# Hybrid transformer block: modulated norm, rotary attention, spatial gating and gated projections

A Trainium2 kernel in Tile, and a series of changes to it. Each change is traced through the code, then its result is given.

The kernel computes 2x2-blocked matrix products with seven products per block, so each pair of weight column tiles takes seven steps that accumulate in the PSUM banks `X`, `Y`, `Z` and `W`. Weights stream through `loads`, `sums` and `preps`: `want` fetches quadrants, forms their sums and splits each into a high and a low part in a `W` tile, up to three products ahead of the matmuls. Much of the rest, such as rotary embedding, layer norm, attention, stores and table loads, is hung on numbered steps by `later` and run by `do_hooks` before, in the middle of or after a step. The first `NFIRST` pairs run product by product so that the inputs `T[p]` can be built meanwhile. Tile derives the semaphores from the order in which the code is traced and gives each tile a slot of its tag at its first write.

## The inputs

The reference program's inputs, by name, type and shape:

~~~text
x: float32 [1, 2048, 1024]
c: float32 [1, 1024]
positions: int32 [1, 2048]
w_ada: float32 [1, 1024, 3072]
b_ada: float32 [1, 3072]
g_pre: float32 [1, 1024]
g_post: float32 [1, 1024]
w_in: float32 [1, 1024, 4864]
sinks: float32 [1, 8]
ln_v_g: float32 [1, 512]
ln_v_b: float32 [1, 512]
w_s: float32 [1, 4, 128, 128]
b_s: float32 [1, 4, 128]
w_proj_a: float32 [1, 512, 1024]
w_proj_b: float32 [1, 512, 1024]
w_out: float32 [1, 1024, 1024]
~~~

## The kernel

This version passes the check below. Parts that the changes do not touch are left out, as marked.

~~~python
import math
from contextlib import ExitStack
import concourse.bass as bass
import concourse.tile as tile
from concourse import mybir
from concourse._compat import with_exitstack
F32 = mybir.dt.float32
F32R = mybir.dt.float32r
I32 = mybir.dt.int32
AF = mybir.ActivationFunctionType
ALU = mybir.AluOpType
AX = mybir.AxisListType
P = 128
D = 1024
KT = D // P
SEQ = 2048
NG = 4
TG = 512
NS = 2
NT = 1024
NB = SEQ // P
NEG = -1e30
EPS = 1e-6
SM = 0.125
MAGIC = 12582912.0
NPAIR = 19
LA = 3
C_C, C_BSH, C_BSC, C_GPRE, C_LNG, C_LNB, C_INV, C_SGN = 0, 8, 16, 24, 32, 36, 40, 41
NCOL = 42
def _pieces(v, bits):
    hi = round(v * 2.0**bits) / 2.0**bits
    return hi, v - hi
TWO_PI = 2.0 * math.pi
D1 = math.remainder(2.0**22, TWO_PI)
D0 = math.remainder(2.0**12, TWO_PI)
D1A, D1B = _pieces(D1, 11)
D0A, D0B = _pieces(D0, 11)
P1, P2 = _pieces(TWO_PI, 11)
BANK = ("X", "W", "Y", "X", "Y", "Z", "Y")
FRESH = (True, True, False, False, False, False, False)
NFIRST = 4
NLAST = 2
@with_exitstack
def hybrid_block(ctx: ExitStack, tc: tile.TileContext, xt, x, wada, wgate, wI, wP, wO,
                 colc, rowc, bs, sinks, ws, pos, consts, mcp, out):
    nc = tc.nc
    act, dve, pool, pe, sp = nc.scalar, nc.vector, nc.gpsimd, nc.tensor, nc.sync
    cp = ctx.enter_context(tc.tile_pool(name="cp", bufs=1))
    wp = ctx.enter_context(tc.tile_pool(name="wp", bufs=1))
    sb = ctx.enter_context(tc.tile_pool(name="sb", bufs=1))
    mp = ctx.enter_context(tc.tile_pool(name="mp", bufs=3))
    pX = ctx.enter_context(tc.tile_pool(name="pX", bufs=1, space=bass.MemoryType.PSUM))
    pb = ctx.enter_context(tc.tile_pool(name="pb", bufs=2, space=bass.MemoryType.PSUM))
    pS = ctx.enter_context(tc.tile_pool(name="pS", bufs=1, space=bass.MemoryType.PSUM))
    uid = [0]
    def nm(s):
        uid[0] += 1
        return f"{s}_{uid[0]}"
    BUFS = {"T": 7, "W": 4, "raw": 8, "S": 4, "e": 6, "m": 4, "x": 10, "q": 5, "v": 1, "P": 2}
    def t2(tag, shape, dt=F32):
        return sb.tile(shape, dt, tag=tag, name=nm(tag), bufs=BUFS[tag])
    def w_new():
        t = wp.tile([P, 2 * 512], F32R, tag="W", name=nm("W"), bufs=BUFS["W"])
        return t.rearrange("p (a b) -> p a b", a=2)
    def T_new(dt=F32R):
        return sb.tile([P, 8 * 512], dt, tag="T", name=nm("T"), bufs=BUFS["T"])
    def flat(tag, dt=F32):
        return t2(tag, [P, 512], dt)
    def const(shape, name, dt=F32):
        return cp.tile(shape, dt, tag=name, name=name)
    def small(n, tag):
        return mp.tile([P, n], F32, tag=tag, name=nm(tag))
    def bank():
        return pb.tile([P, 512], F32, tag="b", name=nm("b"))
# ... lines 75 to 107 left out
    AS = const([P, 2 * KT], "AS")
    A, SH = AS[:, 0:KT], AS[:, KT : 2 * KT]
    DS = const([P, 16], "DS")[:, 0:4]
    wT = const([P, 4, P], "wT")
    Tt = const([P, 4, P], "Tt")
    BK = {b: pX.tile([P, 512], F32, tag=b, name=f"bank{b}") for b in "XYZW"}
    def pow_rstd(dst, src, scale, eps=EPS):
        n = src.shape[1]
        v = small(n, "pw")
# ... lines 117 to 136 left out
    taken, due = [0], []
    def low_now():
        while due:
            due.pop(0)()
    def fetch_to(k):
        while cur["load"] < len(loads) and loads[cur["load"]][0] <= min(k, cur["cap"]):
            loads[cur["load"]][1]()
            cur["load"] += 1
    def sum_to(n):
        while cur["sum"] < min(n, len(sums)):
            for f in sums[cur["sum"]]:
                f()
            cur["sum"] += 1
    def want(n):
        while cur["prep"] < min(n + 1, len(preps)):
            k = cur["prep"]
            fetch_to(k + 4)
            low_now()
            sum_to(k + 1)
            ready.append(w_of(preps[k]()))
            sum_to(k + 1 + cur["ahead"])
            fetch_to(k + 5)
            cur["prep"] += 1
    def w_get():
        n = taken[0]
        taken[0] += 1
        want(n + LA if n > NFIRST else NFIRST - 1)
        if n + LA >= len(preps):
            low_now()
        w = ready[n]
        ready[n] = None
        return w
# ... lines 169 to 173 left out
    hooks, slot = {}, [0]
    def later(n, f, post=False):
        hooks.setdefault((slot[0] + n, post), []).append(f)
    def do_hooks(post):
        for f in hooks.pop((slot[0], post), ()):
            f()
    def step(body):
        do_hooks(False)
        body()
        do_hooks(True)
        slot[0] += 1
    def fetch(env, key, src, tag="raw"):
        def f():
            r = flat(tag) if tag != "P" else t2("P", [P, 528])[:, 0:512]
            sp.dma_start(r if len(src.shape) == 2 else r.rearrange("p (a b) -> p a b", a=src.shape[1]), src)
            env[key] = r
        return f
    def combos(env, n, first):
        def keep(i, t):
            if n is not None:
                later(1, lambda: sp.dma_start(sS[n][i], t))
        second = sub if first else psub
        two = "A22" if first else "A11"
        def s1():
            env["S1"] = flat("S")
            (add if first else lambda o, a, b: psub(o, a, b, ALU.add))(env["S1"], env["A21"], env["A22"])
            keep(0, env["S1"])
        def s3():
            second(env["A21"], env["A11"], env["A21"])
            keep(2, env["A21"])
        def s2():
            env["S2"] = env[two]
            second(env["S2"], env["S1"], env["A11"])
            keep(1, env["S2"])
        def s4():
            low_now()
            second(env["A12"], env["A12"], env["S2"])
            keep(3, env["A12"])
        def last():
            return env["A22b"] if first else env["A22"]
        sums.extend([[], [s1], [s2], [], [s3], [s4], []] if first else [[s1, s3], [], [s2], [], [s4], [], []])
        preps.extend([lambda k=k: env[k] for k in ("A11", "S1", "S2", "A12", "A21", "A12")] + [last])
    def stream_fresh(quads, n=None):
        env, at = {}, len(preps)
        first = n is not None and n < NFIRST
        plan = [(0, "A11", "raw"), (1, "A21", "raw"), (1, "A22", ("P", "P", "x", "x")[n] if first else "raw"),
                (3, "A12", "S" if first else "raw")]
        if first:
            plan.append((6, "A22b", "raw"))
        for off, key, tag in plan:
            loads.append((at + off, fetch(env, key, quads[key[:3]], tag)))
        combos(env, n, first)
    def stream_stored(quads, n):
        env, at = {}, len(preps)
        srcs = (quads["A11"], sS[n][0], sS[n][1], quads["A12"], sS[n][2], sS[n][3], quads["A22"])
        for off, src in enumerate(srcs):
            loads.append((at + off, fetch(env, off, src)))
            preps.append(lambda off=off: env[off])
            sums.append([])
    def wI_quads(n):
        return {k: wI[n, i] for i, k in enumerate(("A11", "A12", "A21", "A22"))}
    def p_quads(n):
        return {f"A{f + 1}{k + 1}": wP[2 * n + f][:, :, 256 * k : 256 * (k + 1)].rearrange("a p c -> p a c")
                for f in range(2) for k in range(2)}
# ... lines 238 to 241 left out
    def by_product(m):
        lo = len(preps) - 7 * m
        for z in (preps, sums):
            z[lo:] = [z[lo + 7 * i + p] for p in range(7) for i in range(m)]
        mine = [(lo + ((k - lo) % 7) * m + (k - lo) // 7, f) for k, f in loads if k >= lo]
        loads[:] = [z for z in loads if z[0] < lo] + sorted(mine, key=lambda z: z[0])
    def presum(n, q):
        env = {}
        for key in ("A11", "A21", "A22", "A12"):
            fetch(env, key, q[key], "x")()
        def s13():
            env["S1"] = flat("S")
            psub(env["S1"], env["A21"], env["A22"], ALU.add)
            psub(env["A21"], env["A11"], env["A21"])
            store(2, sS[n][0], env["S1"])
            store(2, sS[n][2], env["A21"])
        def s2():
            psub(env["A11"], env["S1"], env["A11"])
            store(2, sS[n][1], env["A11"])
        def s4():
            psub(env["A12"], env["A12"], env["A11"])
            store(2, sS[n][3], env["A12"])
        later(3, s13)
        later(5, s2)
        later(6, s4)
    for n in range(NPAIR - NLAST):
        stream_fresh(wI_quads(n), n)
        if n == NFIRST - 1:
            by_product(NFIRST)
    for n in range(NPAIR - NLAST, NPAIR):
        stream_stored(wI_quads(n), n)
    by_product(NLAST)
    for n in range(NPAIR):
        stream_stored(wI_quads(n), n)
    by_product(NLAST)
    for n in range(2):
        stream_fresh(p_quads(n))
    for n in range(2, 4):
        stream_stored(p_quads(n), NPAIR + n - 2)
    by_product(2)
    for s in range(1, NS):
        for j in range(KT):
            for ab in range(2):
                env, at = {}, len(preps)
                loads.append((at, fetch(env, 0, wP[j, ab])))
                preps.append(lambda env=env: env[0])
                sums.append([])
    for s in range(NS):
        for i in range(4):
# ... lines 291 to 312 left out
    class Block:
        def __init__(self, banks, evac, tag="e"):
            self.b, self.evac, self.tag = banks, evac, tag
        def run(self, p, w, T):
            b = self.b
            mm3(b[BANK[p]], w, T[p], range(2), FRESH[p], False)
            do_hooks("mid")
            mm3(b[BANK[p]], w, T[p], range(2, 4), False, True)
            if p == 0:
                if b["W"] is not b["Y"]:
                    self.copy("Y", "X")
            elif p == 1:
                self.wsb = flat(self.tag)
                act.copy(self.wsb, b["W"])
                if b["W"] is b["Y"]:
                    self.copy("Y", "X")
            elif p == 2:
                if b["Z"] is not b["X"]:
                    self.copy("Z", "Y")
            elif p == 3:
                self.evac("11", b["X"], True)
                if b["Z"] is b["X"]:
                    self.copy("Z", "Y")
            elif p == 4:
                c = flat("e")
                add(c, b["Y"], self.wsb)
                self.evac("22", c, False)
            elif p == 5:
                add(self.wsb, b["Z"], self.wsb)
                self.evac("12", self.wsb, False)
            else:
                self.evac("21", b["Y"], True)
        def copy(self, to, of):
            act.copy(self.b[to], self.b[of])
    class Pair:
        def __init__(self, n, banks):
            self.n, self.b, self.two = n, banks, banks[0]["W"] is banks[0]["Y"]
            self.g = {}
        def gates(self, key):
            j, h = 2 * self.n + ft(key), half(key)
            tags = ("m" if key[0] == "1" else "S", "q")
            for ab in range(2):
                t = self.g[key, ab] = flat(tags[ab])
                sp.dma_start(t, g_s[8 * ab + j][h])
        def run(self, p, w, T):
# ... lines 358 to 396 left out
            else:
                self.out("21", [self.b[ab]["Y"] for ab in both])
        def copy(self, to, of):
            for ab in range(2):
                act.copy(self.b[ab][to], self.b[ab][of])
# ... lines 402 to 407 left out
    def two_banks(x, y):
        return {"X": x, "Z": x, "Y": y, "W": y}
    ET = mybir.EngineType
# ... lines 411 to 415 left out
    def silu_c():
        dve.scalar_tensor_tensor(out=cact, in0=th, scalar=1.0, in1=col[:, C_C : C_C + KT], op0=ALU.add, op1=ALU.mult)
        dve.tensor_scalar(out=cact, in0=cact, scalar1=0.5, scalar2=None, op0=ALU.mult)
    def warm(n, m=4):
        for _ in range(n):
            pe.matmul(BK["X"][:, 0 : m * P], ones, wide[:, 0:m, :], start=True, stop=True, skip_group_check=True)
    adaw = [[T_new(F32).rearrange("p (a b) -> p a b", a=4) for _ in range(2)] for _ in range(2)]
    rg = const([P, D], "rg")
    xh = [[None, None] for _ in range(KT)]
    for kt in range(4):
        xh[kt][1] = flat("q") if kt < 3 else ropew[:, 6, :]
# ... lines 427 to 429 left out
    for kt in range(4):
        xh[4 + kt][0] = flat("x")
    def x_load(h):
        for kt in range(KT):
            sp.dma_start(xh[kt][h], xt[0, kt][:, h * 512 : (h + 1) * 512])
    def ada_load(hf):
        for kk in range(KT):
            sp.dma_start(adaw[hf][kk // 4][:, kk % 4, :], wada[hf, kk])
    x_load(0)
    ada_load(0)
    fetch_to(2)
    x_load(1)
    cur["cap"] = NFIRST - 1
    fetch_to(NFIRST - 1)
    def rope_steps():
        a, n1, r, n0, s = (ropew[:, i, :] for i in range(5))
        def tsc(o, i, s1, op0, s2=None, op1=None):
            if op1 is None:
                dve.tensor_scalar(out=o, in0=i, scalar1=s1, scalar2=None, op0=op0)
            else:
                dve.tensor_scalar(out=o, in0=i, scalar1=s1, scalar2=s2, op0=op0, op1=op1)
        def stt(o, i, sc, i1):
            dve.scalar_tensor_tensor(out=o, in0=i, scalar=sc, in1=i1, op0=ALU.mult, op1=ALU.add)
        tsc(a, BK["Y"], col[:, C_INV : C_INV + 1], ALU.mult)
        yield
        tsc(n1, a, 2.0**-22, ALU.mult, MAGIC, ALU.add)
        yield
        tsc(n1, n1, -MAGIC, ALU.add)
        yield
        stt(r, n1, -(2.0**22), a)
        yield
        tsc(n0, r, 2.0**-12, ALU.mult, MAGIC, ALU.add)
        yield
        tsc(n0, n0, -MAGIC, ALU.add)
        yield
        stt(r, n0, -(2.0**12), r)
        yield
        tsc(a, r, MAGIC * 2.0**-11, ALU.add)
        yield
        tsc(a, a, -MAGIC * 2.0**-11, ALU.add)
        yield
        dve.tensor_tensor(out=r, in0=r, in1=a, op=ALU.subtract)
        yield
        stt(s, n1, D1A, a)
        yield
        stt(s, n0, D0A, s)
        yield
        stt(r, n1, D1B, r)
        yield
        stt(r, n0, D0B, r)
        yield
        dve.tensor_tensor(out=a, in0=s, in1=r, op=ALU.add)
        yield
        tsc(a, a, 1.0 / TWO_PI, ALU.mult, MAGIC, ALU.add)
        yield
        tsc(a, a, -MAGIC, ALU.add)
        yield
        stt(s, a, -P1, s)
        yield
        stt(r, a, -P2, r)
        yield
        dve.tensor_tensor(out=r, in0=s, in1=r, op=ALU.add)
        yield
        tsc(r, r, 3.1415925, ALU.min, -3.1415925, ALU.max)
        yield
        tsc(a, r, -1.0, ALU.mult)
        yield
        dve.tensor_tensor(out=a, in0=a, in1=r, op=ALU.max)
        yield
        tsc(a, a, -1.0, ALU.mult, math.pi / 2, ALU.add)
    def rope_out():
        for i, k in ((1, 2), (0, 0)):
            t = ropew[:, k, :]
            act.activation(out=t, in_=t, func=AF.Sin)
            sp.dma_start(cs_s[i], t)
    rope_it = rope_steps()
    def rope_do(n):
        for _ in range(n):
            next(rope_it, None)
    sq, rbs, rs0 = [None, None], [None, None], [None, None]
    sq_of = []
    def squares(h, kts, now=True):
        for kt in kts:
            if kt == 0:
                sq[h] = flat("e")
                act.activation(out=sq[h], in_=xh[kt][h], func=AF.Square)
            else:
                t = flat("m") if now or kt < 5 else flat("e")
                act.activation(out=t, in_=xh[kt][h], func=AF.Square)
                sq_of.append(t)
                if now:
                    square_sums(h)
    def square_sums(h):
        while sq_of:
            add(sq[h], sq[h], sq_of.pop(0))
# ... lines 525 to 532 left out
    def rstd_out(h, b):
        for i in range(4):
            pe.matmul(b[:, i * P : (i + 1) * P], rs0[h][:, i : i + 1].broadcast_to([P, P]), ident,
                      start=True, stop=True, skip_group_check=True)
        rbs[h] = flat("e")
        act.copy(rbs[h], b)
    def positions():
        f, pick = ropew[0:NG, 5, :], ropew[0:NG, 4, 0:P]
        one = pick.rearrange("p (g r) -> p g r", g=NG)
        pool.memset(pick, 1.0)
        for d in (1, -1):
            pool.affine_select(out=one, in_=one, pattern=[[-d, NG], [0, 32]], compare_op=ALU.is_ge, fill=0.0,
                               base=0, channel_multiplier=d)
        dve.tensor_copy(f, posi)
        pe.matmul(BK["Y"], pick, f, start=True, stop=True, skip_group_check=True)
    def scaled(kt, h):
        dve.scalar_tensor_tensor(out=xh[kt][h], in0=xh[kt][h], scalar=A[:, kt : kt + 1],
                                 in1=rbs[h], op0=ALU.mult, op1=ALU.mult)
    rows = {}
    def ada_row(hf, kks):
        if hf not in rows:
            rows[hf] = rows.get("bank") or bank()
        for kk in kks:
            for i in range(2):
                pe.matmul(rows[hf][64 * i : 64 * (i + 1), :], cact[:, kk : kk + 1].broadcast_to([P, 64]),
                          adaw[hf][kk // 4][:, kk % 4, i * 512 : (i + 1) * 512],
                          start=kk == 0, stop=kk == KT - 1, skip_group_check=True)
    def ada_rows_out(hf):
        rows[hf, "sb"] = flat("e")
        act.copy(rows[hf, "sb"], rows[hf])
    def ada_fin(hf):
        o = rows.get("bank") or bank()
        for kt in range(4):
            pe.matmul(o[:, 2 * kt : 2 * kt + 2], rows[hf, "sb"][:, kt * P : (kt + 1) * P], ident[:, 0:P:64],
                      start=True, stop=True, skip_group_check=True)
        o2 = o[:, 0:8].rearrange("p (n two) -> p two n", two=2)
        c4 = slice(4 * hf, 4 * hf + 4)
        def tt(dst, a, b, op):
            dve.tensor_tensor(out=dst, in0=a, in1=b, op=op)
        tt(A[:, c4], o2[:, 1], col[:, C_BSC + 4 * hf : C_BSC + 4 * hf + 4], ALU.add)
        dve.scalar_tensor_tensor(out=A[:, c4], in0=A[:, c4], scalar=1.0, in1=col[:, C_GPRE + 4 * hf : C_GPRE + 4 * hf + 4],
                                 op0=ALU.add, op1=ALU.mult)
        tt(SH[:, c4], o2[:, 0], col[:, C_BSH + 4 * hf : C_BSH + 4 * hf + 4], ALU.add)
        if hf:
            tt(DS, SH[:, 4:8], SH[:, 0:4], ALU.subtract)
    T = [None] * 7
# ... lines 579 to 607 left out
    def t_part(p, i):
        if i < 4:
            t_y(p, i)
        if 1 <= i < 5:
            t_d(p, i - 1)
            t_hi(p, i - 1)
        if i >= 2:
            t_lo(p, i - 2)
    T[0], T[1] = t_new(), t_new()
    warm(2)
    positions()
    rope_do(5)
    squares(0, range(2))
    tanh_c()
    squares(0, range(2, KT))
    silu_c()
    rope_do(2)
    warm(6)
    rstd(0, BK["Z"])
    ada_row(0, range(0, 2))
    rstd_out(0, BK["W"])
    rope_do(13)
    ada_row(0, range(2, 8))
    want(1)
    low_now()
    ada_load(1)
    cur["cap"] = 3 * NFIRST - 1
    ada_rows_out(0)
    warm(1, 2)
    ada_fin(0)
    warm(3)
    squares(1, range(0, 2), False)
    for i in range(6):
        t_part(0, i)
        if i == 2:
            want(2)
        elif i == 4:
            low_now()
        squares(1, range(i + 2, i + 3), False)
    want(NFIRST - 1)
    square_sums(1)
    low_now()
    rope_do(26)
    rope_out()
    ropet = {}
    def load_rope(s):
        for h in range(2):
            g = 2 * s + h
            for i, key in enumerate("cs"):
                t = flat("m")
                for r in range(4):
                    at = 64 * (r // 2) + r % 2
                    sp.dma_start(t[at : at + 64 : 2, :] if at < 64 else t[at:P:2, :], cs_s[i][32 * g : 32 * (g + 1), :])
                if key == "s":
                    later(3, lambda t=t: act.activation(out=t, in_=t, func=AF.Copy, scale=col[:, C_SGN : C_SGN + 1]))
                ropet[key, h] = t
    def setup_sgu():
        sp.dma_start(wT, ws)
        sp.dma_start(Tt.rearrange("p g t -> p (g t)"), bs.broadcast_to([P, 512]))
        def mask():
            pool.affine_select(out=wT, in_=wT, pattern=[[0, 4], [1, P]], compare_op=ALU.is_ge, fill=0.0,
                               base=0, channel_multiplier=-1)
        def go():
            rw = bank()
            pe.matmul(rw, ones, wT.rearrange("p g t -> p (g t)"), start=True, stop=True)
            later(1, lambda: fin(rw))
        def fin(rw):
            for g in range(4):
                dve.scalar_tensor_tensor(out=Tt[:, g, :], in0=rw[:, g * P : (g + 1) * P],
                                         scalar=col[:, C_LNB + g : C_LNB + g + 1], in1=Tt[:, g, :],
                                         op0=ALU.mult, op1=ALU.add)
        later(3, mask)
        later(5, go, True)
# ... lines 681 to 691 left out
    def ev_vb(s, c0):
        def ev(key, src, psum):
            t = flat("e") if psum else src
            act.activation(out=t, in_=src, func=AF.Gelu)
            store(1, vb_s[2 * s + half(key)][:, c0 + ft(key), :], t)
        return ev
    def ln_step(s, i):
        t = t2("q", [P, 4, P])
        sp.dma_start(t, vb_s[2 * s + i // 4][:, :, (i % 4) * P : (i % 4 + 1) * P])
        st = {}
        def turn():
            st["b"] = bank()
            for c in range(4):
                pe.transpose(st["b"][:, c * P : (c + 1) * P], t[:, c, :], ident)
        def stats():
            bst, mv, rv = small(6, "bst"), small(2, "mv"), small(1, "rv")
            dve.bn_stats(out=bst, in_=st["b"])
            dve.bn_aggr(out=mv, in_=bst)
            pow_rstd(rv, mv[:, 1:2], 1.0)
            st["mv"] = mv, rv
        def norm():
            mv, rv = st["mv"]
            vn = flat("q")
            dve.tensor_scalar(out=vn, in0=st["b"], scalar1=mv[:, 0:1], scalar2=rv, op0=ALU.subtract, op1=ALU.mult)
            store(1, vn_s[s][:, i, :], vn)
        later(4, turn, True)
        later(5, stats)
        later(6, norm)
    def rope_finish(h, R, put_out, wait):
        st = {}
        def turn():
            st["hi"] = flat("x", F32R)
            st["rot"] = st["hi"].bitcast(F32)
            for r in range(2):
                sp.dma_start(st["rot"][r:P:2, :], R[1 - r : P : 2, :])
        def mix():
            psub(st["rot"], st["rot"], ropet["s", h], ALU.mult)
            dve.tensor_tensor(out=R, in0=R, in1=ropet["c", h], op=ALU.mult)
        def both():
            add(R, R, st["rot"])
            act.copy(st["hi"], R)
        def low():
            sub(R, R, st["rot"])
        later(1 + wait, turn)
        later(5 + wait, mix)
        later(6 + wait, both, True)
        later(8 + wait, low)
        later(9 + wait, lambda: put_out(st["rot"], R))
    def rope_in(src, psum, tag):
        if not psum:
            return src
        R = flat(tag)
        act.copy(R, src)
        return R
    def ev_kv(s):
        def ev(key, src, psum):
            h = half(key)
            if ft(key) == 0:
                def put_out(hi, lo):
                    ks = slice(P + s * NT + h * 512, P + s * NT + (h + 1) * 512)
                    for i, t in enumerate((hi, lo)):
                        sp.dma_start(k_s[:, i, ks], t)
                rope_finish(h, rope_in(src, psum, "e"), put_out, (9, 3)[h] if s == 0 else h)
            else:
                t = src
                if psum:
                    t = flat("e")
                    act.copy(t, src)
                def turn():
                    b = bank()
                    for c in range(4):
                        pe.transpose(b[:, c * P : (c + 1) * P], t[:, c * P : (c + 1) * P], ident)
                    def out_():
                        o = flat("qS"[s])
                        act.copy(o, b)
                        at = 1 + s * 8 + h * 4
                        store(1, v_s[:, at : at + 4, :], o.rearrange("p (a b) -> p a b", a=4))
                    later(1, out_)
                later((3, 10)[h] if s == 0 else 2, turn, True)
        return ev
    def ev_q(s, g0):
        def ev(key, src, psum):
            h, g = half(key), g0 + ft(key)
            def put_out(hi, lo):
                for i, t in enumerate((hi, lo)):
                    sp.dma_start(q_s[s][:, i, g, h * 512 : (h + 1) * 512], t)
            rope_finish(h, rope_in(src, psum, "x"), put_out, ("11", "22", "12", "21").index(key))
        return ev
    def silu2(src, dst, psum, then=None):
        act.activation(out=dst, in_=src, func=AF.Tanh, scale=0.5)
        def go():
            dve.scalar_tensor_tensor(out=dst, in0=dst, scalar=1.0, in1=src, op0=ALU.add, op1=ALU.mult)
            if then is not None:
                then()
        later(0 if psum else 1, go, psum)
    def ev_za(s, g0):
        def ev(key, src, psum):
            t = flat("e")
            silu2(src, t, psum)
            store(2, za_s[2 * s + half(key)][:, g0 + ft(key), :], t)
        return ev
    def ev_g(s, j):
        def ev(key, src, psum):
            t = flat("e") if psum else src
            act.activation(out=t, in_=src, func=AF.Tanh, scale=0.5)
            store(1, g_s[j + 8 * ft(key)][2 * s + half(key)], t)
        return ev
    def uz_load(s, c, st):
        for h in range(2):
            st["v", h] = t2("x", [P, 4, P])
            sp.dma_start(st["v", h], vn_s[s][:, 4 * h : 4 * h + 4, c * P : (c + 1) * P])
    def ev_uz(s, c, st):
        def sv(h):
            b = bank()
            for ch in range(4):
                pe.matmul(b[:, ch * P : (ch + 1) * P], st["v", h][:, ch, :], wT[:, c, :], start=True, stop=True)
            later(1, lambda: sv_out(h, b))
        def sv_out(h, b):
            t = flat("x")
            dve.scalar_tensor_tensor(out=t.rearrange("p (c t) -> p c t", c=4),
                                     in0=b.rearrange("p (c t) -> p c t", c=4),
                                     scalar=col[:, C_LNG + c : C_LNG + c + 1],
                                     in1=Tt[:, c, None, :].broadcast_to([P, 4, P]), op0=ALU.mult, op1=ALU.add)
            st["sv", h] = t
        for h in range(2):
            later(2 * h, lambda h=h: sv(h), True)
        def fin(h):
            t = st["sv", h]
            dve.tensor_tensor(out=t, in0=t, in1=st["u", h], op=ALU.mult)
            dve.tensor_tensor(out=t, in0=t, in1=st["z", h], op=ALU.mult)
            store(1, yb_s[2 * s + h][:, c, :], t)
        def ev(key, src, psum):
            h = half(key)
            if ft(key) == 0:
                t = flat("e") if psum else src
                act.activation(out=t, in_=src, func=AF.Gelu)
                st["u", h] = t
                if ("z", h) in st:
                    later(1, lambda: fin(h))
            else:
                t = st["z", h] = flat("e")
                silu2(src, t, psum, (lambda: fin(h)) if ("u", h) in st else None)
        return ev
    def att_block(b):
# ... lines 836 to 853 left out
        def scores(kv):
            q, k = st.pop(("qk", kv))
            S = pS.tile([P, 2, 512], F32, tag="s", name=nm("s"))
# ... lines 857 to 917 left out
    def h1_stats(i):
        for h in range(2):
            t = flat("S")
            sp.dma_start(t, x[8 + i][:, h * 512 : (h + 1) * 512])
            later(3, lambda t=t, h=h: act.activation(out=t, in_=t, func=AF.Square,
                                                     accum_out=ss1[:, 2 * i + h : 2 * i + h + 1]))
# ... lines 924 to 946 left out
    def keep_T(dst, kt, hs, plain, n):
        a1, a2, b1, b2 = hs
        st = {}
        def one(key, a, b, p):
            def f():
                st[key] = flat("S")
                psub(st[key], a, st[b] if isinstance(b, str) else b)
                store(2, dst[p][kt], st[key])
            return f
# ... lines 956 to 959 left out
        if plain:
            store(n, dst[0][kt], a1)
            store(n, dst[3][kt], b1)
            store(n + 1, dst[5][kt], b2)
    def o_step(kt):
        hs = []
        for k in (kt, kt + 4):
            for h in range(2):
                hs.append(flat("x"))
                sp.dma_start(hs[-1], wO[k][:, h * 512 : (h + 1) * 512])
        keep_T(oT, kt, hs, False, 3)
    def gate_step(kk):
        for h in range(2):
            w = flat("S")
            sp.dma_start(w, wgate[kk][:, h * 512 : (h + 1) * 512])
            o = rg[:, h * 512 : (h + 1) * 512]
            def go(w=w, o=o):
                if kk == 0:
                    dve.tensor_scalar(out=o, in0=w, scalar1=cact[:, 0:1], scalar2=None, op0=ALU.mult)
                else:
                    dve.scalar_tensor_tensor(out=o, in0=w, scalar=cact[:, kk : kk + 1], in1=o, op0=ALU.mult, op1=ALU.add)
            later(3, go)
    def gate_end(h):
        sl = slice(h * 512, (h + 1) * 512)
        bg, gp = flat("x"), flat("x")
        sp.dma_start(bg, rowc[0:1, sl].broadcast_to([P, 512]))
        sp.dma_start(gp, rowc[1:2, sl].broadcast_to([P, 512]))
        o = rg[:, sl]
        def go():
            b = bank()
            pe.matmul(b, ones, o, start=True, stop=True)
            later(1, lambda: fin(b))
        def fin(b):
            dve.tensor_tensor(out=o, in0=b, in1=bg, op=ALU.add)
            dve.tensor_tensor(out=o, in0=o, in1=gp, op=ALU.mult)
        later(2, go, True)
# ... lines 996 to 998 left out
    def p_src(p):
# ... lines 1000 to 1002 left out
        return [z[h][:, 2 * k + i, :] for z in (ya_s, yb_s) for i in range(2)]
    def y_step(i):
        hs = []
        for k in (i % 2, i % 2 + 2):
            for h in range(2):
                hs.append(flat("x"))
                sp.dma_start(hs[-1], (ya_s, yb_s)[i // 2][h][:, k, :])
        keep_T(pT, i, hs, False, 3)
# ... lines 1011 to 1024 left out
    def merge(s, j, h):
        ga, gb = gts.pop((s, j, h))
        add(ga, ga, gb)
        store(1, m_s[2 * s + h][:, j, :], ga)
    def run_all():
        nonlocal T
        for s in range(NS):
            uz = [{} for _ in range(4)]
            kinds = [lambda: ev_vb(s, 0), lambda: ev_vb(s, 2), lambda: ev_kv(s), lambda: ev_g(s, 0), lambda: ev_q(s, 0),
                     lambda: ev_q(s, 2), lambda: ev_za(s, 0), lambda: ev_za(s, 2)]
            kinds += [lambda c=c: ev_uz(s, c, uz[c]) for c in range(4)]
            kinds += [lambda j=j: ev_g(s, j) for j in range(1, 8)]
            if s == 0:
                later(24, setup_sgu)
                later(28, zero_heads)
            later((23, 12)[s], lambda s=s: load_rope(s))
            for i in range(8):
                later((27 + 5 * i // 2, 17 + 3 * i)[s], lambda i=i: ln_step(s, i))
            for c in range(4):
                later(52 + 7 * c, lambda c=c: uz_load(s, c, uz[c]))
            for i in range(8):
                for off, post, f in att_block(s * 8 + i):
                    later(62 + 8 * i + off, f, post)
            if s == 0:
                for i in range(8):
                    later(30 + 5 * i, lambda i=i: h1_stats(i))
                later(71, h1_rstd)
                for kt in range(4):
                    later(76 + 10 * kt, lambda kt=kt: h1_step(kt))
                for i in range(NLAST):
                    later(91 + 10 * i, lambda i=i: presum(NPAIR - NLAST + i, wI_quads(NPAIR - NLAST + i)))
            else:
                for i in range(4):
                    later((1, 57, 64, 71)[i], lambda i=i: y_step((2, 3, 0, 1)[i]))
                for i in range(2):
                    later((78, 83)[i], lambda i=i: presum(NPAIR + i, p_quads(2 + i)))
                for kk in range(KT):
                    later(30 + 7 * kk, lambda kk=kk: gate_step(kk))
                for h in range(2):
                    later((91, 98)[h], lambda h=h: gate_end(h))
                for kt in range(4):
                    later(94 + 6 * kt, lambda kt=kt: o_step(kt))
            n0 = 0
            if s == 0:
                n0 = NFIRST
                S = pS.tile([P, 2, 512], F32, tag="s", name=nm("s"))
                bX = bank()
                rows["bank"] = bank()
                bks = [two_banks(BK["X"], BK["W"]), two_banks(BK["Y"], BK["Z"]), two_banks(S[:, 0, :], S[:, 1, :]),
                       two_banks(bX, rows["bank"])]
                blks = [Block(bks[i], kinds[i](), "mmee"[i]) for i in range(NFIRST)]
                def second_half():
                    ada_row(1, range(2))
                    rstd_out(1, BK["W"])
                    sum_to(2 * NFIRST - 1)
                    want(NFIRST)
                    ada_row(1, range(2, 8))
                    for i in range(6):
                        t_part(1, i)
                        if i == 2:
                            low_now()
                            ada_rows_out(1)
                        elif i == 4:
                            want(NFIRST + 1)
                def second_rows():
                    low_now()
                    ada_fin(1)
                    want(NFIRST + 3)
                    for i in range(2):
                        t_part(2, i)
                    low_now()
                def fetch_all():
                    cur["cap"] = 1 << 30
                later(NFIRST - 2, lambda: rstd(1, BK["Z"]), True)
                later(NFIRST - 1, second_half, True)
                later(NFIRST, fetch_all, True)
                later(NFIRST, second_rows, "mid")
                later(NFIRST, lambda: sp.dma_start(mcpt, mcp))
                later(NFIRST, lambda: sp.dma_start(snk8, sinks.broadcast_to([P, 8])))
                later(12, lambda: dve.tensor_scalar(out=snk8, in0=snk8, scalar1=1.0 / SM, scalar2=None, op0=ALU.mult))
                for i in range(2, 6):
# ... lines 1106 to 1109 left out
                for p in range(7):
                    for i in range(NFIRST):
                        w = w_get()
                        step(lambda: blks[i].run(p, w, T))
            for n in range(n0, NPAIR - NLAST):
                blk = Block(BK, kinds[n]())
                for p in range(7):
                    w = w_get()
                    step(lambda: blk.run(p, w, T))
            bks = [two_banks(BK["X"], BK["W"]), two_banks(BK["Y"], BK["Z"])]
            blks = [Block(bks[i], kinds[NPAIR - NLAST + i]()) for i in range(NLAST)]
            nT = [None] * 7
            for p in range(7):
                if s == 0:
                    t_load(nT, p, 2, hT[p])
                else:
                    t_load(nT, p, 2, p_src(p))
                for i in range(NLAST):
                    w = w_get()
                    step(lambda: blks[i].run(p, w, T))
            T = nT
        S = pS.tile([P, 2, 512], F32, tag="s", name=nm("s"))
        c = S[:, 0, :], S[:, 1, :], bank(), bank()
        for n in range(2):
            blk = Pair(n, (BK, {"X": c[0], "W": c[1], "Y": c[2], "Z": c[3]}))
            for p in range(7):
                w = w_get()
                step(lambda: blk.run(p, w, T))
        blks = [Pair(2, (two_banks(BK["X"], BK["W"]), two_banks(BK["Y"], BK["Z"]))),
                Pair(3, (two_banks(c[0], c[1]), two_banks(c[2], c[3])))]
        nT = [None] * 7
        for p in range(7):
            if p < 4:
                t_load(nT, p, 2, yab(1, p), 8 if p > 1 else None)
# ... lines 1144 to 1148 left out
        T = nT
        for s in range(1, NS):
            Y4, nT = T, [None] * 7
            for j in range(KT):
                if j % 2 == 0:
                    bk = [BK["X"], BK["Y"], BK["Z"], BK["W"]]
                else:
                    S = pS.tile([P, 2, 512], F32, tag="s", name=nm("s"))
                    bk = [S[:, 0, :], bank(), S[:, 1, :], bank()]
                for p in range(4):
                    if p % 2 == 0:
# ... lines 1160 to 1172 left out
            T = nT
# ... lines 1174 to 1184 left out
    def ev_out(s, i):
        st = {}
        for r in range(2):
            row = s * 8 + r * 4 + i
            st[r] = ([], small(2, "yss"), {})
            def get(r=r, row=row):
                for f in range(2):
                    st[r][0].append(flat("x"))
                    sp.dma_start(st[r][0][f], x[row][:, f * 512 : (f + 1) * 512])
            later(1 + r, get)
        def ev(key, src, psum):
            r, f = ft(key), half(key)
            xr, ss, ys = st[r]
# ... lines 1198 to 1224 left out
def _layout(inputs):
# ... lines 1226 to 1229 left out
    r = {}
    r["xt"] = f(x.reshape(NS, NT, KT, P).transpose(0, 2, 3, 1))
    r["x"] = f(x.reshape(NB, P, D))
    wada = a["w_ada"][0].reshape(KT, P, 3, KT, P)
    r["wada"] = f(wada[:, :, :2].reshape(KT, P, 2, 2, 512).transpose(3, 0, 1, 2, 4)).reshape(2, KT, P, 1024)
    r["wgate"] = f(wada[:, :, 2]).reshape(KT, P, D)
    w = a["w_in"][0]
    o = np.cumsum([0, 512, 128, 128, 512, 512, 512, 512, 2048])
    wq, wk, wv, wza, wu, wvb, wzb, wg = (w[:, o[i] : o[i + 1]] for i in range(8))
    heads = np.arange(512).reshape(2, 4, 64).transpose(1, 0, 2).reshape(-1)
    wq, wk = (z.reshape(D, -1, 2, 32).transpose(0, 1, 3, 2).reshape(D, -1) for z in (wq, wk))
    wq, wza = wq[:, heads], wza[:, heads]
    def gates(j):
        return [wg[:, j * P : (j + 1) * P], wg[:, D + j * P : D + (j + 1) * P]]
    cols = [wvb, wk, wv] + gates(0) + [wq, wza]
    for c in range(4):
        cols += [wu[:, c * P : (c + 1) * P], wzb[:, c * P : (c + 1) * P]]
    for j in range(1, KT):
        cols += gates(j)
    q = np.concatenate(cols, axis=1).reshape(2, 4, P, NPAIR, 2, P)
    r["wI"] = f(q.transpose(3, 4, 0, 2, 1, 5)).reshape(NPAIR, 4, P, 512)
    pa = a["w_proj_a"][0][heads].reshape(4, P, KT, P)
    pb = a["w_proj_b"][0].reshape(4, P, KT, P)
    r["wP"] = f(np.stack([pa, pb]).transpose(3, 0, 2, 1, 4)).reshape(KT, 2, P, 512)
    r["wO"] = f(a["w_out"][0].reshape(KT, P, D))
    col = np.zeros((P, NCOL), np.float32)
    ba = a["b_ada"][0].reshape(3, KT, P)
    col[:, C_C : C_C + 8] = a["c"][0].reshape(KT, P).T
    col[:, C_BSH : C_BSH + 8] = ba[0].T
    col[:, C_BSC : C_BSC + 8] = ba[1].T
    col[:, C_GPRE : C_GPRE + 8] = a["g_pre"][0].reshape(KT, P).T
    col[:, C_LNG : C_LNG + 4] = a["ln_v_g"][0].reshape(4, P).T
    col[:, C_LNB : C_LNB + 4] = a["ln_v_b"][0].reshape(4, P).T
    inv = np.float32(10000.0) ** (-np.arange(32, dtype=np.float32) / np.float32(32))
    col[:, C_INV] = np.tile(inv, 4)
    col[:, C_SGN] = np.tile(np.float32([-1.0, 1.0]), 64)
    r["colc"] = col
    r["rowc"] = f(np.stack([a["b_ada"][0][2048:], a["g_post"][0]]))
    r["bs"] = f(a["b_s"][0].reshape(1, 512))
# ... lines 1269 to 1276 left out
_ORDER = ["xt", "x", "wada", "wgate", "wI", "wP", "wO", "colc", "rowc", "bs", "sinks", "ws", "pos", "consts", "mcp"]
def kernel(**inputs):
# ... lines 1279 to 1286 left out
    for name in _ORDER:
        a = data[name]
        arrays[f"in_{name}"] = a
        args.append(nc.dram_tensor(f"in_{name}", a.shape, _mybir.dt.from_np(a.dtype), kind="ExternalInput").ap())
    args.append(nc.dram_tensor("out_0", (SEQ, D), _mybir.dt.float32, kind="ExternalOutput").ap())
# ... lines 1292 to 1296 left out
~~~

## The check

Each version is built for the chip and then run in the instruction-level simulator with its race detector on. The run must end, and the outputs must be finite and agree with the reference within bounds. A version can fail by a data race (a PSUM bank conflict among them), a semaphore race, a deadlock, NaN or inf, wrong values, a read of memory that it has not written, or a refusal by the build. The simulator fills memory that was never written with NaN and refuses most reads of bytes that still belong to an earlier tile. Tile gives a tile its slot at its first write; tiles of one tag take their slots in the order in which the code first writes them, while other ready work may be reordered; a deadlock over slots is found when the kernel is built.

## Change 1, to the kernel above

~~~diff
--- before.py
+++ after.py
@@ -268,6 +268,9 @@
         stream_fresh(wI_quads(n), n)
         if n == NFIRST - 1:
             by_product(NFIRST)
+            for i in range(2):
+                sums[2 * NFIRST - 2].extend(sums[2 * NFIRST + i])
+                sums[2 * NFIRST + i] = []
     for n in range(NPAIR - NLAST, NPAIR):
         stream_stored(wI_quads(n), n)
     by_product(NLAST)
@@ -632,6 +635,7 @@
     low_now()
     ada_load(1)
     cur["cap"] = 3 * NFIRST - 1
+    rope_do(26)
     ada_rows_out(0)
     warm(1, 2)
     ada_fin(0)
@@ -647,20 +651,21 @@
     want(NFIRST - 1)
     square_sums(1)
     low_now()
-    rope_do(26)
     rope_out()
     ropet = {}
-    def load_rope(s):
+    def load_rope(s, ns):
+        def one(h, i, key):
+            g = 2 * s + h
+            t = flat("m")
+            for r in range(4):
+                at = 64 * (r // 2) + r % 2
+                sp.dma_start(t[at : at + 64 : 2, :] if at < 64 else t[at:P:2, :], cs_s[i][32 * g : 32 * (g + 1), :])
+            if key == "s":
+                later(3, lambda: act.activation(out=t, in_=t, func=AF.Copy, scale=col[:, C_SGN : C_SGN + 1]))
+            ropet[key, h] = t
         for h in range(2):
-            g = 2 * s + h
             for i, key in enumerate("cs"):
-                t = flat("m")
-                for r in range(4):
-                    at = 64 * (r // 2) + r % 2
-                    sp.dma_start(t[at : at + 64 : 2, :] if at < 64 else t[at:P:2, :], cs_s[i][32 * g : 32 * (g + 1), :])
-                if key == "s":
-                    later(3, lambda t=t: act.activation(out=t, in_=t, func=AF.Copy, scale=col[:, C_SGN : C_SGN + 1]))
-                ropet[key, h] = t
+                later(ns[2 * h + i], lambda h=h, i=i, key=key: one(h, i, key))
     def setup_sgu():
         sp.dma_start(wT, ws)
         sp.dma_start(Tt.rearrange("p g t -> p (g t)"), bs.broadcast_to([P, 512]))
@@ -751,7 +756,7 @@
                     ks = slice(P + s * NT + h * 512, P + s * NT + (h + 1) * 512)
                     for i, t in enumerate((hi, lo)):
                         sp.dma_start(k_s[:, i, ks], t)
-                rope_finish(h, rope_in(src, psum, "e"), put_out, (9, 3)[h] if s == 0 else h)
+                rope_finish(h, rope_in(src, psum, "e"), put_out, (6, 2)[h] if s == 0 else h)
             else:
                 t = src
                 if psum:
@@ -1037,7 +1042,7 @@
             if s == 0:
                 later(24, setup_sgu)
                 later(28, zero_heads)
-            later((23, 12)[s], lambda s=s: load_rope(s))
+            load_rope(s, ((12, 14, 22, 24), (10, 11, 12, 13))[s])
             for i in range(8):
                 later((27 + 5 * i // 2, 17 + 3 * i)[s], lambda i=i: ln_step(s, i))
             for c in range(4):
@@ -1074,11 +1079,10 @@
                        two_banks(bX, rows["bank"])]
                 blks = [Block(bks[i], kinds[i](), "mmee"[i]) for i in range(NFIRST)]
                 def second_half():
-                    ada_row(1, range(2))
                     rstd_out(1, BK["W"])
+                    ada_row(1, range(8))
                     sum_to(2 * NFIRST - 1)
                     want(NFIRST)
-                    ada_row(1, range(2, 8))
                     for i in range(6):
                         t_part(1, i)
                         if i == 2:
@@ -1131,7 +1135,7 @@
         S = pS.tile([P, 2, 512], F32, tag="s", name=nm("s"))
         c = S[:, 0, :], S[:, 1, :], bank(), bank()
         for n in range(2):
-            blk = Pair(n, (BK, {"X": c[0], "W": c[1], "Y": c[2], "Z": c[3]}))
+            blk = Pair(n, (BK, {"W": c[0], "Z": c[1], "X": c[2], "Y": c[3]}))
             for p in range(7):
                 w = w_get()
                 step(lambda: blk.run(p, w, T))
~~~

The change moves two `s2` sums into an earlier `sums` entry, finishes `rope_do` sooner, loads the rope tables in four hooks with shorter waits, groups `ada_row(1, ...)`, and remaps a `Pair` bank dictionary. Two things are to be checked: whether each moved `s2` runs after its `S1`, `A11` and `A22` are written, and whether each `ropet` tile gets an `m` slot and each sine tile is sign-scaled before `mix` reads it.

`by_product(NFIRST)` moves offset p of pair i to entry 4p + i, so the four `s1` stand in `sums[4]` to `sums[7]`. `sums[6]` becomes `s1` of pair 2 followed by `s2` of pairs 0 and 1. `sum_to` walks upward, so entries 4 and 5 have already written both `S1`. `A11` of these pairs has load indices 0 and 1, `A21` and `A22` have 4 and 5, all fetched by `want(NFIRST - 1)`. `s2` overwrites `A22` after `s1` has read it, so its operands are there.

Tag `m` has four slots. `wsb` of blocks 0 and 1 takes two at steps 4 and 5, and is stored at slots 21 and 22. The tables at 12 and 14 take the other two; those at 22 and 24 take the freed ones. Sign scaling runs at 17 and 27. Block 2 delivers the keys at steps 14 and 22, so `mix` runs at 14 + 5 + 6 = 25 and 22 + 5 + 2 = 29. In the second pass scaling is at 14 and 16, `mix` at 22 and 25.

The remapped `Pair` dictionary still names four distinct banks, and the two `b` slots hold `c[2]` and `c[3]` whichever is written first.

Verdict: it passes the check.

Result: the version passed the check.

## Change 2, to the kernel above

~~~diff
--- before.py
+++ after.py
@@ -1131,7 +1131,7 @@
         S = pS.tile([P, 2, 512], F32, tag="s", name=nm("s"))
         c = S[:, 0, :], S[:, 1, :], bank(), bank()
         for n in range(2):
-            blk = Pair(n, (BK, {"X": c[0], "W": c[1], "Y": c[2], "Z": c[3]}))
+            blk = Pair(n, (BK, {"X": c[0], "Y": c[1], "Z": c[2], "W": c[3]}))
             for p in range(7):
                 w = w_get()
                 step(lambda: blk.run(p, w, T))
@@ -1241,7 +1241,7 @@
     wq, wza = wq[:, heads], wza[:, heads]
     def gates(j):
         return [wg[:, j * P : (j + 1) * P], wg[:, D + j * P : D + (j + 1) * P]]
-    cols = [wvb, wk, wv] + gates(0) + [wq, wza]
+    cols = [wvb, wk, wv, wq[:, 0:256]] + gates(0) + [wq[:, 256:512], wza]
     for c in range(4):
         cols += [wu[:, c * P : (c + 1) * P], wzb[:, c * P : (c + 1) * P]]
     for j in range(1, KT):
~~~

The change assigns the second bank dictionary of `Pair` in another order and moves the first 256 columns of `wq` ahead of `gates(0)` in `cols`. Two things are to be checked: whether the tiles behind `c` obtain their slots in the order in which `Pair.run` first writes them, and whether each entry of `kinds` stands at the pair index where `cols` places its columns.

`c[0]` and `c[1]` are the halves of one `S` tile; `c[2]` and `c[3]` are two tiles of tag `b`, and `pb` has two slots. The new dictionary puts "Z" on `c[2]` and "W" on `c[3]`. In `BANK`, "W" comes at product 1 and "Z" at product 5. Slots follow first writes, not the `bank()` calls, and two slots hold both tiles in either order. The four names still mean four different banks, so this place holds.

`_layout` cuts `cols` into `NPAIR` groups of 256 columns. `wvb` fills pairs 0 and 1, `wk` with `wv` pair 2. Now `wq[:, 0:256]` is pair 3 and `gates(0)` is pair 4. Pair n always uses `wI[n]` and `kinds[n]`, and `kinds` still has `ev_g(s, 0)` at index 3 and `ev_q(s, 0)` at index 4.

Query columns therefore pass through `Tanh` into `g_s[0]` and `g_s[8]`, and gate columns are rotated and stored as query groups 0 and 1 of `q_s`. Everything stays finite and ordered, but in both passes these gates and scores come from the wrong weights.

Verdict: it gives wrong values.

Result: the version gave wrong values.

~~~text
output 0 (1, 2048, 1024): relative error 1.537e-01 (under 2e-2 is asked for); farthest at (0, 1161, 436): 5.81816291809082 for 2.7354533672332764
~~~

## Change 3, to the kernel above

~~~diff
--- before.py
+++ after.py
@@ -437,10 +437,9 @@
             sp.dma_start(adaw[hf][kk // 4][:, kk % 4, :], wada[hf, kk])
     x_load(0)
     ada_load(0)
-    fetch_to(2)
-    x_load(1)
     cur["cap"] = NFIRST - 1
     fetch_to(NFIRST - 1)
+    x_load(1)
     def rope_steps():
         a, n1, r, n0, s = (ropew[:, i, :] for i in range(5))
         def tsc(o, i, s1, op0, s2=None, op1=None):
@@ -551,7 +550,7 @@
     rows = {}
     def ada_row(hf, kks):
         if hf not in rows:
-            rows[hf] = rows.get("bank") or bank()
+            rows[hf] = bank()
         for kk in kks:
             for i in range(2):
                 pe.matmul(rows[hf][64 * i : 64 * (i + 1), :], cact[:, kk : kk + 1].broadcast_to([P, 64]),
@@ -640,13 +639,11 @@
     for i in range(6):
         t_part(0, i)
         if i == 2:
-            want(2)
+            want(NFIRST - 1)
         elif i == 4:
             low_now()
         squares(1, range(i + 2, i + 3), False)
-    want(NFIRST - 1)
     square_sums(1)
-    low_now()
     rope_do(26)
     rope_out()
     ropet = {}
~~~

The change issues `x_load(1)` after the first weight loads, gives each `ada_row` half its own `bank()`, and prepares all first weights at `i == 2` with fewer `low_now` calls. Two things are to be checked: whether `rows[1]`, `bX` and `rows["bank"]` can take turns in the two `b` slots, and whether every prepared `W` tile has its low part before `mm3` reads it.

`pb` has two `b` slots, each taken at a tile's first write. `rows[0]` and the `o` of `ada_fin(0)` are read before step 0. Step 3 writes `bX`, as product 0 of block 3. After it `second_half` writes `rows[1]` into the other slot, and `ada_rows_out(1)` at its `i == 2` is the last reader. `rows["bank"]` is first written as `o` of `ada_fin(1)`, in the middle of step 4, so it takes the slot of `rows[1]`. Block 3 reuses it as "W" only at step 7. Two tiles at most are live.

`want` calls `low_now()` before each prep, so only the newest prep can lack its low part. `want(1)` and the `low_now()` after it close preps 0 and 1. At `i == 2` `want(NFIRST - 1)` makes preps 2 and 3 and closes 2; `low_now()` at `i == 4` closes 3, all before step 0. `second_half` closes 4, and `second_rows` closes 5, 6 and 7. From step 5 on `w_get` asks for prep n + 3, which closes n + 2; n was closed before.

`x_load(1)` issues the same loads into the same tiles, only later.

Verdict: it passes the check.

Result: the version passed the check.

## Change 4, on top of change 3

~~~diff
--- before.py
+++ after.py
@@ -38,7 +38,7 @@
 P1, P2 = _pieces(TWO_PI, 11)
 BANK = ("X", "W", "Y", "X", "Y", "Z", "Y")
 FRESH = (True, True, False, False, False, False, False)
-NFIRST = 4
+NFIRST = 3
 NLAST = 2
 @with_exitstack
 def hybrid_block(ctx: ExitStack, tc: tile.TileContext, xt, x, wada, wgate, wI, wP, wO,
@@ -550,7 +550,7 @@
     rows = {}
     def ada_row(hf, kks):
         if hf not in rows:
-            rows[hf] = bank()
+            rows[hf] = rows.get("bank") or bank()
         for kk in kks:
             for i in range(2):
                 pe.matmul(rows[hf][64 * i : 64 * (i + 1), :], cact[:, kk : kk + 1].broadcast_to([P, 64]),
~~~

The change lowers `NFIRST` from four to three and lets `ada_row` reuse `rows["bank"]` when it exists. Two things are to be checked: whether the `load_rope` hooks, sign scaling included, still precede `mix` for the key block at its new slots, and whether `second_half`, `second_rows` and the later hooks write each `T[p]` before `Block.run` reads it.

With `NFIRST` at 3 the first three pairs take steps 3p + i. Block 2 is the key block, so its "11" result appears at step 3 * 3 + 2 = 11 and its "12" result at step 5 * 3 + 2 = 17. `rope_finish` gets the waits `(9, 3)[h]`, and `mix` is hooked at `later(5 + wait, mix)`: 11 + 14 = 25 for the first half and 17 + 8 = 25 for the second. `load_rope` still runs at slot 23 and hooks the scaling by `col[:, C_SGN : C_SGN + 1]` three slots later, at 26.

Both `mix` calls therefore read sine tables that are loaded but not yet multiplied by -1 on the even partitions. Tile follows the traced order, so the scaling waits for those reads. The even rows of all 1024 keys of the first pass get their rotated term with the wrong sign, and `put_out` stores them in `k_s`.

The printed `T` hooks move with `NFIRST`: `second_half` finishes `T[1]` after step 2, ahead of step 3, and `second_rows` begins `T[2]` in step 3, ahead of step 6. The keys decide: attention scores against them are finite but wrong.

Verdict: it gives wrong values.

Result: the version gave wrong values.

~~~text
output 0 (1, 2048, 1024): relative error 2.196e-02 (under 2e-2 is asked for); farthest at (0, 513, 377): 1.6566880941390991 for 0.5498819947242737
~~~

## Change 5, on top of change 3

~~~diff
--- before.py
+++ after.py
@@ -550,7 +550,7 @@
     rows = {}
     def ada_row(hf, kks):
         if hf not in rows:
-            rows[hf] = bank()
+            rows[hf] = rows.get("bank") or bank()
         for kk in kks:
             for i in range(2):
                 pe.matmul(rows[hf][64 * i : 64 * (i + 1), :], cact[:, kk : kk + 1].broadcast_to([P, 64]),
@@ -560,7 +560,7 @@
         rows[hf, "sb"] = flat("e")
         act.copy(rows[hf, "sb"], rows[hf])
     def ada_fin(hf):
-        o = rows.get("bank") or bank()
+        o = bank()
         for kt in range(4):
             pe.matmul(o[:, 2 * kt : 2 * kt + 2], rows[hf, "sb"][:, kt * P : (kt + 1) * P], ident[:, 0:P:64],
                       start=True, stop=True, skip_group_check=True)
@@ -630,7 +630,7 @@
     want(1)
     low_now()
     ada_load(1)
-    cur["cap"] = 3 * NFIRST - 1
+    cur["cap"] = 8
     ada_rows_out(0)
     warm(1, 2)
     ada_fin(0)
~~~

The change lets `ada_row` reuse `rows["bank"]`, makes `ada_fin` always take a new `bank()`, and sets the load cap to 8. Two things are to be checked: whether every tile that `want` and `sum_to` read before `fetch_all` is loaded under that cap, and whether `o` in `ada_fin(1)` can get a `b` slot while `bX` and `rows["bank"]` are in use.

`by_product` gives the first pairs' loads the indices 0 to 3 for `A11`, 4 to 7 for `A21` and `A22`, 12 to 15 for `A12` and 24 to 27 for `A22b`. No load has an index from 8 to 11, so a cap of 8 admits the same loads as 3 * 4 - 1 = 11. Before `fetch_all` the preps are `A11` and, up to `want(NFIRST + 3)`, `S1`, which need indices up to 7. This place holds.

`pb` has two `b` slots. Step 3 writes `bX`, the first. `second_half` then runs `ada_row(1, ...)` into `rows["bank"]`, the second. Block 3 keeps `bX` as "Z" until step 23 and `rows["bank"]` as "Y" until step 27.

`second_rows` runs between the two `mm3` calls of step 4, and `ada_fin(1)` there makes a third tile, `o`. Its `pe.matmul` waits for a slot. The kernel lists the tensor engine in `tc.manual_schedule`, so the rest of step 4 and products 1 to 6 of block 3 stand behind it. `o` waits for block 3 to release a bank, and block 3 waits for `o`.

Verdict: it deadlocks.

Result: the version deadlocked.

~~~text
DeadlockException: Deadlock detected!
Tile b_72_699 (needed by I-700, InstMatmult from kernel.py::565) is waiting for a slot of tag 'b' of pool 'pb' (bufs=2); all of that tag's slots are held by b_60_576, b_61_577.
If the tiles on a line above must be live at the same time, raise bufs= for their tag or give some of them another tag.
  line 1289, in kernel: with _tile.TileContext(nc) as tc:
~~~

## Change 6, on top of change 3

~~~diff
--- before.py
+++ after.py
@@ -550,7 +550,7 @@
     rows = {}
     def ada_row(hf, kks):
         if hf not in rows:
-            rows[hf] = bank()
+            rows[hf] = rows.get("bank") or bank()
         for kk in kks:
             for i in range(2):
                 pe.matmul(rows[hf][64 * i : 64 * (i + 1), :], cact[:, kk : kk + 1].broadcast_to([P, 64]),
@@ -764,7 +764,7 @@
                         at = 1 + s * 8 + h * 4
                         store(1, v_s[:, at : at + 4, :], o.rearrange("p (a b) -> p a b", a=4))
                     later(1, out_)
-                later((3, 10)[h] if s == 0 else 2, turn, True)
+                later((10, 3)[h] if s == 0 else 2, turn, True)
         return ev
     def ev_q(s, g0):
         def ev(key, src, psum):
~~~

The change lets `ada_row` reuse `rows["bank"]` and swaps the first-pass delays of the two value-transpose hooks in `ev_kv`. Two things are to be checked: whether the `bank()` of each `turn` can get a `b` slot given how long `bX` and `rows["bank"]` stay live, and whether holding `t` until its later `turn` leaves enough `e` slots for the work between.

`pb` has two `b` slots. Block 3 uses `two_banks(bX, rows["bank"])`: `bX` is written at step 3, and `rows["bank"]` after it, now by `ada_row(1, ...)` in `second_half`. `bX` serves as "Z" until product 5 at step 5 * 4 + 3 = 23, and `rows["bank"]` as "Y" until product 6 at step 27. Block 2 delivers the "22" values at step 4 * 4 + 2 = 18. Their delay is now `(10, 3)[1]`, which is 3, so `turn` runs after step 21 and calls `bank()` while both slots are taken.

The transposes of that `turn` wait on the tensor engine for a slot. The kernel lists the tensor engine in `tc.manual_schedule`, which makes it issue its instructions, transposes and matmuls alike, in the order written. The matmuls of steps 22 to 27 stand behind, among them steps 23 and 27, which must finish before `bX` and `rows["bank"]` can be released. The transposes wait for those steps, and those steps wait for the transposes.

As for `e`, the "22" tile would be held only from step 18 to 21. The "21" tile would be held from step 26 to 36, past the point where the schedule has already stopped.

Verdict: it deadlocks.

Result: the version deadlocked.

~~~text
DeadlockException: Deadlock detected!
Tile b_120_1127 (needed by I-1128, InstMatmult from kernel.py::760) is waiting for a slot of tag 'b' of pool 'pb' (bufs=2); all of that tag's slots are held by b_60_576, b_61_577.
If the tiles on a line above must be live at the same time, raise bufs= for their tag or give some of them another tag.
  line 1289, in kernel: with _tile.TileContext(nc) as tc:
~~~

## Change 7, on top of change 1

~~~diff
--- before.py
+++ after.py
@@ -211,7 +211,8 @@
             keep(3, env["A12"])
         def last():
             return env["A22b"] if first else env["A22"]
-        sums.extend([[], [s1], [s2], [], [s3], [s4], []] if first else [[s1, s3], [], [s2], [], [s4], [], []])
+        sums.extend([[], [s1], [s2], [], [s3], [s4], []] if first else
+                    [[], [s1, s3], [s2], [], [s4], [], []] if n == NFIRST else [[s1, s3], [], [s2], [], [s4], [], []])
         preps.extend([lambda k=k: env[k] for k in ("A11", "S1", "S2", "A12", "A21", "A12")] + [last])
     def stream_fresh(quads, n=None):
         env, at = {}, len(preps)
@@ -442,8 +443,6 @@
     ada_load(0)
     fetch_to(2)
     x_load(1)
-    cur["cap"] = NFIRST - 1
-    fetch_to(NFIRST - 1)
     def rope_steps():
         a, n1, r, n0, s = (ropew[:, i, :] for i in range(5))
         def tsc(o, i, s1, op0, s2=None, op1=None):
@@ -554,7 +553,7 @@
     rows = {}
     def ada_row(hf, kks):
         if hf not in rows:
-            rows[hf] = rows.get("bank") or bank()
+            rows[hf] = bank()
         for kk in kks:
             for i in range(2):
                 pe.matmul(rows[hf][64 * i : 64 * (i + 1), :], cact[:, kk : kk + 1].broadcast_to([P, 64]),
@@ -562,11 +561,11 @@
                           start=kk == 0, stop=kk == KT - 1, skip_group_check=True)
     def ada_rows_out(hf):
         rows[hf, "sb"] = flat("e")
-        act.copy(rows[hf, "sb"], rows[hf])
+        act.copy(rows[hf, "sb"][0:64], rows[hf][0:64, :])
     def ada_fin(hf):
         o = rows.get("bank") or bank()
         for kt in range(4):
-            pe.matmul(o[:, 2 * kt : 2 * kt + 2], rows[hf, "sb"][:, kt * P : (kt + 1) * P], ident[:, 0:P:64],
+            pe.matmul(o[:, 2 * kt : 2 * kt + 2], rows[hf, "sb"][0:64, kt * P : (kt + 1) * P], ident[0:64, 0:64:32],
                       start=True, stop=True, skip_group_check=True)
         o2 = o[:, 0:8].rearrange("p (n two) -> p two n", two=2)
         c4 = slice(4 * hf, 4 * hf + 4)
@@ -629,13 +628,15 @@
     rstd(0, BK["Z"])
     ada_row(0, range(0, 2))
     rstd_out(0, BK["W"])
-    rope_do(13)
-    ada_row(0, range(2, 8))
-    want(1)
+    rope_do(9)
+    for kk in range(2, 8):
+        ada_row(0, (kk,))
+        if kk < 7:
+            warm(1, 2)
+    want(0)
     low_now()
     ada_load(1)
     cur["cap"] = 3 * NFIRST - 1
-    rope_do(26)
     ada_rows_out(0)
     warm(1, 2)
     ada_fin(0)
@@ -643,14 +644,13 @@
     squares(1, range(0, 2), False)
     for i in range(6):
         t_part(0, i)
-        if i == 2:
-            want(2)
-        elif i == 4:
-            low_now()
+        if i in (2, 4):
+            want(i // 2)
         squares(1, range(i + 2, i + 3), False)
     want(NFIRST - 1)
     square_sums(1)
     low_now()
+    rope_do(26)
     rope_out()
     ropet = {}
     def load_rope(s, ns):
@@ -780,7 +780,7 @@
             def put_out(hi, lo):
                 for i, t in enumerate((hi, lo)):
                     sp.dma_start(q_s[s][:, i, g, h * 512 : (h + 1) * 512], t)
-            rope_finish(h, rope_in(src, psum, "x"), put_out, ("11", "22", "12", "21").index(key))
+            rope_finish(h, rope_in(src, psum, "x"), put_out, min(2, ("11", "22", "12", "21").index(key)))
         return ev
     def silu2(src, dst, psum, then=None):
         act.activation(out=dst, in_=src, func=AF.Tanh, scale=0.5)
@@ -1036,20 +1036,20 @@
         for s in range(NS):
             uz = [{} for _ in range(4)]
             kinds = [lambda: ev_vb(s, 0), lambda: ev_vb(s, 2), lambda: ev_kv(s), lambda: ev_g(s, 0), lambda: ev_q(s, 0),
-                     lambda: ev_q(s, 2), lambda: ev_za(s, 0), lambda: ev_za(s, 2)]
+                     lambda: ev_g(s, 1), lambda: ev_q(s, 2), lambda: ev_za(s, 0), lambda: ev_za(s, 2)]
             kinds += [lambda c=c: ev_uz(s, c, uz[c]) for c in range(4)]
-            kinds += [lambda j=j: ev_g(s, j) for j in range(1, 8)]
+            kinds += [lambda j=j: ev_g(s, j) for j in range(2, 8)]
             if s == 0:
-                later(24, setup_sgu)
+                later(26, setup_sgu)
                 later(28, zero_heads)
             load_rope(s, ((12, 14, 22, 24), (10, 11, 12, 13))[s])
             for i in range(8):
                 later((27 + 5 * i // 2, 17 + 3 * i)[s], lambda i=i: ln_step(s, i))
             for c in range(4):
-                later(52 + 7 * c, lambda c=c: uz_load(s, c, uz[c]))
+                later(59 + 7 * c, lambda c=c: uz_load(s, c, uz[c]))
             for i in range(8):
                 for off, post, f in att_block(s * 8 + i):
-                    later(62 + 8 * i + off, f, post)
+                    later(63 + 8 * i + off, f, post)
             if s == 0:
                 for i in range(8):
                     later(30 + 5 * i, lambda i=i: h1_stats(i))
@@ -1060,15 +1060,15 @@
                     later(91 + 10 * i, lambda i=i: presum(NPAIR - NLAST + i, wI_quads(NPAIR - NLAST + i)))
             else:
                 for i in range(4):
-                    later((1, 57, 64, 71)[i], lambda i=i: y_step((2, 3, 0, 1)[i]))
+                    later((1, 64, 71, 78)[i], lambda i=i: y_step((2, 3, 0, 1)[i]))
                 for i in range(2):
-                    later((78, 83)[i], lambda i=i: presum(NPAIR + i, p_quads(2 + i)))
+                    later((85, 90)[i], lambda i=i: presum(NPAIR + i, p_quads(2 + i)))
                 for kk in range(KT):
                     later(30 + 7 * kk, lambda kk=kk: gate_step(kk))
                 for h in range(2):
-                    later((91, 98)[h], lambda h=h: gate_end(h))
+                    later((94, 101)[h], lambda h=h: gate_end(h))
                 for kt in range(4):
-                    later(94 + 6 * kt, lambda kt=kt: o_step(kt))
+                    later((6, 98, 104, 110)[kt], lambda kt=kt: o_step(kt))
             n0 = 0
             if s == 0:
                 n0 = NFIRST
@@ -1245,10 +1245,10 @@
     wq, wza = wq[:, heads], wza[:, heads]
     def gates(j):
         return [wg[:, j * P : (j + 1) * P], wg[:, D + j * P : D + (j + 1) * P]]
-    cols = [wvb, wk, wv] + gates(0) + [wq, wza]
+    cols = [wvb, wk, wv] + gates(0) + [wq[:, 0:256]] + gates(1) + [wq[:, 256:512], wza]
     for c in range(4):
         cols += [wu[:, c * P : (c + 1) * P], wzb[:, c * P : (c + 1) * P]]
-    for j in range(1, KT):
+    for j in range(2, KT):
         cols += gates(j)
     q = np.concatenate(cols, axis=1).reshape(2, 4, P, NPAIR, 2, P)
     r["wI"] = f(q.transpose(3, 4, 0, 2, 1, 5)).reshape(NPAIR, 4, P, 512)
~~~

The change reorders gate and query pairs, shifts later hooks, alters early weight preparation, and makes `ada_rows_out` and `ada_fin` use only partitions 0 to 63. Two things are to be checked: whether `q_s` and `za_s` are stored before `att_block` loads them, and whether the partitions that `ident[0:64, 0:64:32]` selects hold the shift row and the scale row.

`kinds` and `cols` both place gate pair 1 between the query pairs, so pairs 4 and 6 carry queries and pairs 7 and 8 `za`. The last query result leaves step 48, and `put_out` follows 9 + 2 slots later, at 59; the attention hooks are counted from slot 63. Pair 8 ends at step 62 and its last `store(2, ...)` falls on slot 64. The queries are stored in time, but what all pairs compute from is already spoiled at the second place.

`ada_row` still writes `rows[hf][64 * i : 64 * (i + 1), :]`. With i = 0 it spreads the shift row over partitions 0 to 63, with i = 1 the scale row over partitions 64 to 127. `ada_rows_out` now copies only `[0:64]`, and the two columns of `ident[0:64, 0:64:32]` select partitions 0 and 32. Both hold the shift row; the scale row is never read.

So `o2[:, 1]`, to which `C_BSC` is added, is the shift. `A` becomes one plus the scale bias plus the shift, times `C_GPRE`, for both halves, and `scaled` multiplies every `xh` tile by it. All operands are written and finite, so only the values are wrong, in every row.

Verdict: it gives wrong values.

Result: the version gave wrong values.

~~~text
output 0 (1, 2048, 1024): relative error 5.359e-01 (under 2e-2 is asked for); farthest at (0, 34, 436): 5.753835678100586 for -4.177703380584717
~~~
